# A change to a kernel

A Trainium2 kernel in raw Bass for eight cores. Each change is traced through the code before it is run; then its result is given, and at the end why.

## The inputs

From the reference program:

~~~python
D_MODEL = 1024
BATCH = 1
SEQ = 1024
DEPTH = 1
ATT_HEAD_DIM = 64
ATT_HEADS_PER_GROUP = 8
ATT_GROUPS = ((128, 1), (512, 4), (2048, 16))
ATT_N_HEADS = ATT_HEADS_PER_GROUP * len(ATT_GROUPS)
ATT_WIDTH = ATT_N_HEADS * ATT_HEAD_DIM
ATT_OUT_WIDTH = ATT_HEADS_PER_GROUP * ATT_HEAD_DIM
ATT_BLOCK = 128
ROPE_THETA = 500000.0
ROPE_DIM = ATT_HEAD_DIM // 4
HGRN_EXPAND = 128
HGRN_HEADS = D_MODEL // HGRN_EXPAND
HGRN_KEY_DIM = HGRN_EXPAND
HGRN_VAL_DIM = D_MODEL // HGRN_HEADS
HGRN_WIDTH = HGRN_HEADS * HGRN_KEY_DIM
HGRN_V_WIDTH = HGRN_HEADS * HGRN_VAL_DIM
HGRN_CHUNK = 64
N_BRANCH = 2
MIX_IN_WIDTH = 3 * ATT_WIDTH + 2 * HGRN_WIDTH + 2 * HGRN_V_WIDTH + N_BRANCH * D_MODEL
D_FF = 2816
PLE_DIM = 256
ALPHA = (2 * DEPTH) ** 0.25
BETA = (8 * DEPTH) ** -0.25
LN_EPS = 1e-5
RMS_EPS = 1e-6
kernel_name = "hybrid_dilated_attn_hgrn2_macaron_deepnorm"
_drawn_inputs = setup_inputs
def setup_inputs(seed: int = 0) -> dict:
    key = jax.random.key(seed)
    ks = jax.random.split(key, 24)
    f32 = jnp.float32
    def nrm(k, shape, scale):
        return jax.random.normal(k, shape, f32) * scale
    def gain(k, shape):
        return 1.0 + 0.05 * jax.random.normal(k, shape, f32)
    def bias(k, shape):
        return 0.02 * jax.random.normal(k, shape, f32)
    x = jax.random.normal(ks[0], (BATCH, SEQ, D_MODEL), f32)
    p = jax.random.normal(ks[1], (DEPTH, BATCH, SEQ, PLE_DIM), f32)
    start = jax.random.randint(ks[2], (BATCH, 1), 0, 4096, dtype=jnp.int32)
    positions = start + jnp.arange(SEQ, dtype=jnp.int32)[None, :]
    return {
        "x": x,
        "p": p,
        "positions": positions,
        "ffn1_w_in": nrm(ks[3], (DEPTH, D_MODEL, 2 * D_FF), D_MODEL ** -0.5),
        "ffn1_w_out": nrm(ks[4], (DEPTH, D_FF, D_MODEL), BETA * D_FF ** -0.5),
        "ln1_g": gain(ks[5], (DEPTH, D_MODEL)),
        "ln1_b": bias(ks[6], (DEPTH, D_MODEL)),
        "w_mix_in": nrm(ks[7], (DEPTH, D_MODEL, MIX_IN_WIDTH), D_MODEL ** -0.5),
        "hgrn_lb_logits": nrm(ks[8], (DEPTH + 1, HGRN_WIDTH), 0.5),
        "hgrn_norm_g": gain(ks[9], (DEPTH, HGRN_V_WIDTH)),
        "w_proj_attn": nrm(ks[10], (DEPTH, ATT_OUT_WIDTH, D_MODEL), ATT_OUT_WIDTH ** -0.5),
        "w_proj_hgrn": nrm(ks[11], (DEPTH, HGRN_V_WIDTH, D_MODEL), HGRN_V_WIDTH ** -0.5),
        "w_mix_out": nrm(ks[12], (DEPTH, D_MODEL, D_MODEL), BETA * D_MODEL ** -0.5),
        "ln2_g": gain(ks[13], (DEPTH, D_MODEL)),
        "ln2_b": bias(ks[14], (DEPTH, D_MODEL)),
        "ffn2_w_in": nrm(ks[15], (DEPTH, D_MODEL, 2 * D_FF), D_MODEL ** -0.5),
        "ffn2_w_out": nrm(ks[16], (DEPTH, D_FF, D_MODEL), BETA * D_FF ** -0.5),
        "ln3_g": gain(ks[17], (DEPTH, D_MODEL)),
        "ln3_b": bias(ks[18], (DEPTH, D_MODEL)),
        "ple_w_proj": nrm(ks[19], (DEPTH, PLE_DIM, D_MODEL), BETA * PLE_DIM ** -0.5),
        "ple_w_gate": nrm(ks[20], (DEPTH, D_MODEL, D_MODEL), D_MODEL ** -0.5),
    }
def setup_inputs(seed=0):
    import zlib
    import numpy as np
    out = dict(_drawn_inputs(seed))
    spreads = {}
    factors = {'hgrn_lb_logits': 6.108, 'hgrn_norm_g': 7.347, 'ln2_b': 2.962, 'ln3_b': 3.028}
    for name, (base, spread) in spreads.items():
        noise = np.random.default_rng([zlib.crc32(name.encode()), seed]).standard_normal(out[name].shape)
        drawn = base * np.exp(spread * noise) if base else spread * noise
        out[name] = __import__('jax').numpy.asarray(drawn.astype(out[name].dtype))
    for name, factor in factors.items():
        out[name] = (out[name] * factor).astype(out[name].dtype)
    return out
~~~

## The kernel

This version passes the check below. Parts that the changes do not touch are left out, as marked.

~~~python
import math
import numpy as np
import concourse.bass as bass
from concourse import mybir
from contextlib import ExitStack
F32 = mybir.dt.float32
F32R = mybir.dt.float32r
I32 = mybir.dt.int32
ACT = mybir.ActivationFunctionType
ALU = mybir.AluOpType
CORES = 8
P = 128
SEQ = 1024
OWN = SEQ // CORES
BEFORE = SEQ - OWN
DM = 1024
HALF = 512
KT = DM // P
# ... lines 19 to 25 left out
GROUPS = 3
PAIRS = 4
DH = 64
ATT_HEADS = 2 * PAIRS
ATT_OUT = ATT_HEADS * DH
ROPE_DIM = 16
ROPE_HALF = ROPE_DIM // 2
# ... lines 33 to 36 left out
PLE_DIM = 256
ROPE_COLS = SEQ + ROPE_HALF
F32_BYTES = 4
RAW_SLOTS = 4
# ... lines 41 to 46 left out
FIRST_UNIT = FILL_BASE - OUT_UNITS
RAW_BEFORE = 2 * FT // RAW_SLOTS
MORE_OUT = 6
RAW_RING = RAW_SLOTS + MORE_OUT
# ... lines 51 to 57 left out
class Weights:
    def __init__(self, nc, ctx, dram):
# ... lines 60 to 66 left out
        self.raw_ready = [ctx.enter_context(nc.semaphore(f"w_raw_ready{s}")) for s in range(RAW_SLOTS)]
        self.hi_ready = ctx.enter_context(nc.semaphore("w_hi_ready"))
        self.ready = ctx.enter_context(nc.semaphore("w_ready"))
        self.used = ctx.enter_context(nc.semaphore("w_used"))
    def raw_place(self, u):
        at = u - FIRST_UNIT
        if u >= ATT_BASE:
            s, use = u % RAW_SLOTS, RAW_BEFORE + STEP_USES + (u - ATT_BASE) // RAW_SLOTS
        elif at % RAW_RING < RAW_SLOTS:
            s, use = (FIRST_UNIT + at % RAW_RING) % RAW_SLOTS, RAW_BEFORE + at // RAW_RING
        else:
            s, use = at % RAW_RING - RAW_SLOTS, at // RAW_RING
# ... lines 79 to 83 left out
        place, arrived, _ = self.raw_place(u)
# ... lines 85 to 91 left out
        place, arrived, _ = self.raw_place(FIRST_UNIT + at)
        sp.dma_start(place, self.dram[unit, :, :]).then_inc(arrived, 16)
    def arrived(self, act, u):
        _, arrived, loads = self.raw_place(u)
# ... lines 96 to 119 left out
LN_TILES = ((0, 4), (4, 6), (6, 8))
LN_BANKS = (1, 3) * KT + (1, 3, 0, 2, 4, 5, 1, 3)
class LayerNorm:
    def __init__(self, nc, ctx, K, name, index, y):
        def sb(n, shape, dt=F32):
            return ctx.enter_context(nc.sbuf_tensor(f"{name}_{n}", shape, dt))
        def sem(n):
            return ctx.enter_context(nc.semaphore(f"{name}_ln_{n}"))
        self.K, self.index = K, index
# ... lines 129 to 133 left out
        self.cols = sb("cols", [P, 2, KT])
        self.step = Step(sem("step"))
# ... lines 136 to 138 left out
        self.low_ready = sem("low_even"), sem("low_odd")
    def loads(self, sp):
        sp.dma_start(self.cols[:, :, :], self.K.ln_cols_dram[self.index, :, :, :]).then_inc(self.loaded, 16)
    def statistics(self, dve, t):
# ... lines 143 to 147 left out
        ins.then_inc(self.step.sem, 1)
    def moments(self, dve, group):
        dve.wait_ge(self.step.sem, self.step.count)
# ... lines 151 to 170 left out
    def row_gpsimd(self, pool, t):
        acc = self.K.acc
        pool.wait_ge(self.scale_ready, self.group(t) + 1)
        pool.tensor_scalar(acc[:, t, :], acc[:, t, :], self.rstd[:, t:t + 1], self.shift[:, t:t + 1],
                           ALU.mult, ALU.add).then_inc(self.xn_ready, 1)
    def turn(self, pe, n):
        K, (first, last), k = self.K, LN_TILES[n // KT], n % KT
        if k == 0:
            pe.wait_ge(self.xn_ready, last)
        if LN_BANKS[n] in LN_BANKS[:n]:
            before = max(x for x in range(n) if LN_BANKS[x] == LN_BANKS[n])
            pe.wait_ge(self.y_ready, before + 1)
        for t in range(first, last):
            ins = pe.transpose(K.ps[LN_BANKS[n]][:, (t - first) * P:(t - first + 1) * P], K.acc[:, t, k * P:(k + 1) * P], K.ident[:, :])
        ins.then_inc(self.turned, 1)
    def part(self, n):
        first, last = LN_TILES[n // KT]
        return (slice(None), n % KT, slice(first * P, last * P))
    def width(self, n):
        first, last = LN_TILES[n // KT]
# ... lines 191 to 194 left out
    def wait_gained(self, eng, n):
        if n == 0:
            eng.wait_ge(self.loaded, 16)
        if n >= 4:
            eng.wait_ge(self.low_ready[n % 2], n // 2 - 1)
# ... lines 200 to 207 left out
    def low(self, eng, n):
# ... lines 209 to 211 left out
        eng.tensor_tensor(self.K.hT_lo[self.part(n)], self.y[:, n % 4, self.width(n)], self.K.hT_hi[self.part(n)].bitcast(F32),
                          ALU.subtract).then_inc(self.low_ready[n % 2], 1)
# ... lines 214 to 217 left out
HG_BLOCKS = 2
# ... lines 219 to 227 left out
STEP_USES = len([at for at in range(len(STEPS)) if at % RAW_RING == 0])
# ... lines 229 to 270 left out
def ffn_block(nc, K, name):
    W, ps, hT_hi, hT_lo, ident = K.W, K.ps, K.hT_hi, K.hT_lo, K.ident
    with ExitStack() as ctx:
        def sb(n, shape, dt=F32):
            return ctx.enter_context(nc.sbuf_tensor(f"{name}_{n}", shape, dt))
        def at(n, shape, place, dt=F32):
            return nc.alloc_sbuf_tensor_at(f"{name}_{n}", shape, dt, offset=place)
        def sem(n):
            return ctx.enter_context(nc.semaphore(f"{name}_{n}"))
# ... lines 280 to 345 left out
        sum_made, w_high, w_ready, product_done = sem("sum_made"), sem("w_high"), sem("w_ready"), sem("product_done")
        first_kept, p5_kept, p7_kept, left_silu, right_silu = (sem(n) for n in ("first_kept", "p5_kept", "p7_kept", "left_silu", "right_silu"))
        combined = sem("combined")
        right_step, g_left_made = sem("right_step"), sem("g_left_made")
        right_stored, left_stored = sem("right_stored"), sem("left_stored")
        g_in = [sem(f"g_in{s}") for s in range(G_SLOTS)]
# ... lines 352 to 358 stand in the diff
            return p + 3 if p < EARLY_PAIRS else 3 * p
        def c21_made(p):
            return p + 3 if p < EARLY_PAIRS else 3 * p + 1
        def sums_made(p):
# ... lines 363 to 480 left out
        def _(act):
# ... lines 482 to 598 left out
            for at in range(4, len(STEPS) + EARLY):
# ... lines 600 to 614 left out
                if at in FILL_KEPT:
# ... lines 616 to 619 left out
                    act.activation(rows[:, index * HALF:(index + 1) * HALF], ps[FILL_BANKS[block % 2]][:, :], ACT.Copy).then_inc(fill_free, 1)
        @block.gpsimd
        def _(pool):
            def sums(p):
# ... lines 624 to 628 left out
                pool.tensor_tensor(s1, u[:, left], u[:, right], ALU.add).then_inc(sum_made, 1)
# ... lines 630 to 637 left out
            def right_half(p):
# ... lines 639 to 641 left out
                pool.tensor_tensor(g_right, p5_sum[p % 2], p7_sum, ALU.add).then_inc(right_step, 1)
                pool.wait_ge(right_step, p57_made(p))
                pool.wait_ge(combined, u_made(p))
                pool.tensor_tensor(g_right, g_right, u_sum, ALU.add).then_inc(right_step, 1)
# ... lines 646 to 669 left out
        def _(dve):
# ... lines 671 to 700 left out
            def u_of(p):
# ... lines 702 to 706 left out
                dve.tensor_tensor(u_sum, bank(p, P6), first_sum[p % 2], ALU.add).then_inc(combined, 1)
            def c12(p):
# ... lines 709 to 714 left out
                dve.tensor_tensor(silu_right, bank(p, P3), u_sum, ALU.add).then_inc(combined, 1)
            def c21(p):
                made(dve, p, P4)
                dve.wait_ge(left_stored, 16 * p)
                dve.tensor_tensor(g_left, bank(p, P4), u_sum, ALU.add).then_inc(combined, 1)
# ... lines 720 to 722 left out
            def add_out(q):
                tiles = out_tiles(q, FT - 1)
                for t in tiles:
                    for c in range(2):
# ... lines 727 to 733 left out
                        dve.scalar_tensor_tensor(a, ps[out_bank(q, t, c)][:, :], 0.5, a, ALU.mult, ALU.add).then_inc(out_free, 1)
# ... lines 735 to 806 left out
        def _(pe):
# ... lines 808 to 866 left out
            def fill_step(at, n):
                if n == 0:
                    for low in L.low_ready:
                        pe.wait_ge(low, KT // 2)
                if n % 4 == 0:
                    if n < 8:
                        pe.wait_ge(out_free, 12)
                    else:
                        pe.wait_ge(fill_free, n // 4 - 1)
# ... lines 876 to 887 left out
class RopeTables:
    def __init__(self, nc, ctx, K, positions):
        def sb(n, shape, dt=F32):
            return ctx.enter_context(nc.sbuf_tensor(f"rope_{n}", shape, dt))
        self.K, self.positions, self.angle, self.x = K, positions, K.sin, K.cos
        self.turns = K.gates[:, 0:ROPE_COLS]
        self.cols, self.freq = sb("cols", [P, 2]), sb("freq", [P, ROPE_HALF])
        self.loaded, self.ready = ctx.enter_context(nc.semaphore("rope_loaded")), ctx.enter_context(nc.semaphore("rope_ready"))
        self.setup = Step(ctx.enter_context(nc.semaphore("rope_setup")))
    def loads(self, sp):
        sp.dma_start(self.positions[:, 0:SEQ], self.K.positions_dram.broadcast_to([P, SEQ])).then_inc(self.loaded, 16)
        sp.dma_start(self.positions[:, SEQ:ROPE_COLS], self.K.own_positions_dram).then_inc(self.loaded, 16)
        sp.dma_start(self.cols[:, :], self.K.rope_cols_dram).then_inc(self.loaded, 16)
        sp.dma_start(self.freq[:, :], self.K.rope_freq_dram.broadcast_to([P, ROPE_HALF])).then_inc(self.loaded, 16)
    def vector(self, dve, part):
        angle, turns, x, after = self.angle[:, :], self.turns, self.x[:, :], self.setup.after
# ... lines 904 to 914 left out
        if part == 2:
# ... lines 916 to 919 left out
            dve.tensor_scalar(by_slot, by_slot, self.cols[:, 1:2], None, ALU.mult).then_inc(self.ready, 1)
# ... lines 921 to 935 left out
class Piece:
    def __init__(self, unit, kind, index, first, width, part=None, parts=4):
        self.unit, self.kind, self.index, self.first, self.width, self.part = unit, kind, index, first, width, part
        self.opens = part in (None, 0)
        self.closes = part in (None, parts - 1)
        self.mark = self.bank_use = self.rope = None
def number_pieces(pieces):
    use = rope = 0
    for mark, p in enumerate(pieces):
        p.mark, p.bank_use = mark, use
# ... lines 946 to 952 left out
def spans(width):
    part = width // -(-width // HALF)
    return [(first, part) for first in range(0, width, part)]
def slab_pieces(unit, kind, index, parts=4):
    return [Piece(unit + q, kind, index, 0, OWN, q, parts) for q in range(parts)]
def project(pe, K, p, bank, third=None, tokens=None):
# ... lines 959 to 976 left out
KEY_SLOTS = [2 * OWN, 5 * OWN, SEQ]
PAIR_UNITS = [("k", 2), ("v", 2), ("k", 1), ("v", 1), ("k", 0), ("v", 0)]
# ... lines 979 to 981 left out
ATT_BASE = FILL_BASE + FILL_UNITS
ATT_UNITS = PAIRS * len(PAIR_UNITS) + 4 * (len(BETWEEN) + len(AT_END))
RES = 4
RES_Q = OWN // RES
OWN_KEYS = {0: 0, 1: 2 * P, 2: 3 * P}
SCORES_FULL, SCORES_RES = 4 * P, P + 7 * RES_Q
SCORES = SCORES_FULL + SCORES_RES
# ... lines 989 to 997 left out
def residue_slots(r, first, count):
    start = OWN + (RES - 1 - r) + RES * first
    return slice(start, start + RES * (count - 1) + 1, RES)
def v_tile_slots():
    tiles = {V_OWN[g]: (g, slice(0, OWN)) for g in range(GROUPS)}
    tiles[V_BEFORE] = (0, slice(OWN, 2 * OWN))
# ... lines 1004 to 1008 left out
def attention_schedule():
    pieces, order, turns = [], [], []
    unit = 0
    def next_unit():
        nonlocal unit
        order.append(("unit", unit))
        unit += 1
        return ATT_BASE + unit - 1
    def turn(*what):
        order.append(("turn", len(turns)))
        turns.append(what)
    def turn_probs(head):
        turn("probs", head, 0)
        turn("probs", head, 1)
    def add(piece):
        pieces.append(piece)
        order.append(("piece", piece))
    for i in range(PAIRS + 1):
        first, second = 2 * i - 2, 2 * i - 1
        if i < PAIRS:
            for x, (kind, g) in enumerate(PAIR_UNITS):
                u = next_unit()
                for n, (at, width) in enumerate(spans(KEY_SLOTS[g])):
                    add(Piece(u, kind, (i, g), at, width))
                    step = 2 * x + n
                    if i == 0 and 1 <= step <= GROUPS:
                        turn("q", step - 1)
                    if i and step == 0:
                        turn("v", i - 1, 3)
                        order.append(("scores", first))
                    if i and step == 1:
                        turn_probs(first)
                        order.append(("scores", second))
                    if i and step == 2:
                        order.append(("values", first))
                    if i and step == 3:
                        turn_probs(second)
                    if i and step == 4:
                        order.append(("values", second))
                    if step == 6:
                        turn("v", i, 0)
                        turn("v", i, 1)
                    if step == 8:
                        turn("v", i, 2)
            for kind, index in BETWEEN.get(i, []):
                for n in range(4):
                    add(slab_pieces(next_unit() - n, kind, index)[n])
        else:
            for n in range(4 * len(AT_END)):
                add(slab_pieces(next_unit() - n % 4, *AT_END[n // 4])[n % 4])
                if n == 1:
                    turn("v", i - 1, 3)
                    order.append(("scores", first))
                if n == 4:
                    turn_probs(first)
                    order.append(("scores", second))
                if n == 7:
                    order.append(("values", first))
                if n == 8:
                    turn_probs(second)
                if n == 11:
                    order.append(("values", second))
    return number_pieces(pieces), order, turns
def attention_block(nc, K):
    W, ps, ident = K.W, K.ps, K.ident
    MAIN, SCORE_FULL, SCORE_RES, TURN, OUT = (0, 1, 2), 3, 4, (5, 6), 7
    PIECES, ORDER, TURNS = attention_schedule()
# ... lines 1076 to 1078 left out
    turn_at = {what: t for t, what in enumerate(TURNS)}
    evacuated = {}
    for p in PIECES:
        evacuated[p.kind, p.index] = p.bank_use + 1
    with ExitStack() as ctx:
        def sb(n, shape, dt=F32):
            return ctx.enter_context(nc.sbuf_tensor(f"att_{n}", shape, dt))
        def sem(n):
            return ctx.enter_context(nc.semaphore(f"att_{n}"))
        cos, sin = K.cos, K.sin
        q_tok = K.gates[:, 0:GROUPS * ATT_OUT].rearrange("p (g c) -> p g c", g=GROUPS)
        qT = sb("qT", [P, GROUPS, PAIRS, OWN])
        q_cos, q_sin = sb("q_cos", [P, 2, ATT_HEADS, ROPE_HALF]), sb("q_sin", [P, 2, ATT_HEADS, ROPE_HALF])
        kT = [[sb(f"kT{s}_{g}", [P, KEY_SLOTS[g]]) for g in range(GROUPS)] for s in range(2)]
        vT = [K.acc[:, 2, 0:KEY_SLOTS[0]], K.acc[:, 2, KEY_SLOTS[0]:KEY_SLOTS[0] + KEY_SLOTS[1]], K.acc[:, 3, :]]
        V = K.acc[:, 0:2, :].rearrange("p s (t c) -> p (s t) c", c=P)
        mask = sb("mask", [P, SCORES])
        z, swapped = sb("z", [P, 2, HALF]), sb("swapped", [P, 2, HALF])
        prob = K.acc[:, 4:6, 0:SCORES]
        probT = K.acc[:, 6:8, 0:len(PROB_TILES) * P].rearrange("p s (t q) -> p s t q", q=P)
        row_max, neg_max = sb("row_max", [P, ATT_HEADS, 2]), sb("neg_max", [P, ATT_HEADS])
        row_sum, inv_sum = sb("row_sum", [P, ATT_HEADS]), sb("inv_sum", [P, ATT_HEADS])
        mask_ready = sem("mask_ready")
        main_done, main_free = sem("main_done"), sem("main_free")
        q_part, q_roped = sem("q_part"), sem("q_roped")
        z_swapped, rope_part, rope_done = sem("z_swapped"), sem("rope_part"), sem("rope_done")
# ... lines 1105 to 1111 stand in the diff
            for n in range(EARLY + RAW_SLOTS, ATT_UNITS + EARLY + RAW_SLOTS):
                W.load(sp, ATT_BASE, n)
        @block.scalar
        def _(act):
            def evacuate(p):
                if not p.closes:
                    return
                act.wait_ge(main_done, p.mark + 1)
                bank = ps[MAIN[p.bank_use % 3]]
# ... lines 1121 to 1132 left out
                act.activation(out, src, ACT.Copy).then_inc(main_free, 1)
# ... lines 1134 to 1138 left out
            for what, x in ORDER:
# ... lines 1140 to 1143 left out
                elif what == "scores":
                    act.wait_ge(negmax_done, x + 1)
                    s = prob[:, x % 2, :]
                    act.activation(s, s, ACT.Exp, bias=neg_max[:, x:x + 1], scale=ATT_SCALE, accum_out=row_sum[:, x:x + 1])\
                       .then_inc(exp_done, 1)
                elif what == "turn" and TURNS[x][0] == "q":
# ... lines 1150 to 1153 left out
                elif what == "turn" and TURNS[x][0] == "probs":
# ... lines 1155 to 1162 left out
                    else:
                        act.activation(probT[:, head % 2, 4:6, :], bank[:, 0:2 * P].rearrange("p (k q) -> p k q", k=2), ACT.Copy)
                        act.activation(probT[0:PROB_TILES[6], head % 2, 6, :], bank[0:PROB_TILES[6], 2 * P:3 * P], ACT.Copy)\
                           .then_inc(turn_free[x % 2], 1)
        @block.gpsimd
        def _(pool):
            def rotate_queries(g):
                heads = q_tok[:, g, :].rearrange("p (h d) -> p h d", d=DH)[:, :, 0:ROPE_DIM]
                halves = heads.rearrange("p h (two f) -> p two h f", two=2)
                steps = 4 * g
                def step(ins):
                    nonlocal steps
                    steps += 1
                    ins.then_inc(q_part, 1)
                for table, out in ((cos, q_cos), (sin, q_sin)):
                    by_token = table[:, SEQ:ROPE_COLS].unsqueeze(1).broadcast_to([P, ATT_HEADS, ROPE_HALF])
                    if g:
                        pool.wait_ge(q_roped, 2 * g)
                    for h in range(2):
                        ins = pool.tensor_tensor(out[:, h, :, :], halves[:, h, :, :], by_token, ALU.mult)
                        step(ins)
                pool.wait_ge(q_part, steps)
                pool.tensor_tensor(halves[:, 0, :, :], q_cos[:, 0, :, :], q_sin[:, 1, :, :], ALU.subtract).then_inc(q_roped, 1)
                pool.tensor_tensor(halves[:, 1, :, :], q_cos[:, 1, :, :], q_sin[:, 0, :, :], ALU.add).then_inc(q_roped, 1)
            for g in range(GROUPS):
                rotate_queries(g)
            for what, p in ORDER:
                if what != "piece" or p.rope is None:
                    continue
# ... lines 1192 to 1200 left out
                pool.tensor_tensor(kT[i % 2][g][:, toks], zp, sp_, ALU.add).then_inc(rope_done, 1)
        @block.vector
        def _(dve):
            def softmax_max(head):
# ... lines 1205 to 1207 left out
                for part, (bank, first, width) in enumerate(((SCORE_FULL, 0, SCORES_FULL), (SCORE_RES, SCORES_FULL, SCORES_RES))):
                    dve.tensor_tensor_reduce(prob[:, head % 2, first:first + width], ps[bank][:, 0:width],
                                             mask[:, first:first + width], 1.0, NEG, ALU.add, ALU.max,
                                             row_max[:, head, part:part + 1]).then_inc(score_free, 1)
                dve.wait_ge(score_free, 2 * head + 2)
                dve.tensor_scalar(neg_max[:, head:head + 1], row_max[:, head, 0:1], row_max[:, head, 1:2], -ATT_SCALE,
# ... lines 1214 to 1220 left out
            for what, x in ORDER:
                if what == "unit":
                    split(x + AHEAD)
                elif what == "piece" and x.rope is not None:
                    n = x.rope
                    dve.wait_ge(main_free, x.bank_use + 1)
# ... lines 1227 to 1231 left out
                elif what == "turn" and TURNS[x][0] == "v":
# ... lines 1233 to 1238 left out
                    for t in range(4):
                        rows = width_of(V_SLOTS[at + t][1])
                        if len(full) == 4:
                            if t:
                                continue
# ... lines 1244 to 1247 left out
                elif what == "values":
                    dve.wait_ge(exp_done, x + 1)
                    dve.reciprocal(inv_sum[:, x:x + 1], row_sum[:, x:x + 1]).then_inc(inv_done, 1)
                    dve.wait_ge(inv_done, x + 1)
                    dve.wait_ge(values_done, x + 1)
                    cols = slice(x * DH, (x + 1) * DH)
                    dve.tensor_scalar(K.att_out[:, cols], ps[OUT][:, cols], inv_sum[:, x:x + 1], None, ALU.mult).then_inc(out_read, 1)
        @block.tensor
        def _(pe):
            def piece(p):
                if p.opens and p.bank_use >= 3:
                    pe.wait_ge(main_free, p.bank_use - 2)
                project(pe, K, p, ps[MAIN[p.bank_use % 3]]).then_inc(main_done, 1)
            def scores(head):
                i, rows = head // 2, slice(head % 2 * DH, (head % 2 + 1) * DH)
                q, k = [qT[:, g, i, :] for g in range(GROUPS)], kT[i % 2]
                for g in range(GROUPS):
# ... lines 1265 to 1271 left out
                for g in (1, 2):
                    pe.matmul(full[:, OWN_KEYS[g]:OWN_KEYS[g] + P], q[g][rows, :], k[g][rows, 0:OWN], start=True, stop=True)
# ... lines 1274 to 1279 left out
            def turn(t):
                bank = ps[TURN[t % 2]]
                if t >= 2:
                    pe.wait_ge(turn_free[t % 2], t // 2)
                if TURNS[t][0] == "q":
                    g = TURNS[t][1]
                    pe.wait_ge(q_roped, 2 * g + 2)
                    for i in range(PAIRS):
                        ins = pe.transpose(bank[:, i * P:(i + 1) * P], q_tok[:, g, i * P:(i + 1) * P], ident[:, :])
                elif TURNS[t][0] == "probs":
                    _, head, part = TURNS[t]
                    pe.wait_ge(exp_done, head + 1)
                    for n in range(4 * part, min(4 * part + 4, len(PROB_TILES))):
                        width = PROB_TILES[n]
                        ins = pe.transpose(bank[0:width, n % 4 * P:(n % 4 + 1) * P], prob[:, head % 2, n * P:n * P + width], ident[:, :])
                else:
                    _, i, part = TURNS[t]
                    for n in range(4):
                        g, slots = V_SLOTS[4 * part + n]
                        pe.wait_ge(main_free, evacuated["v", (i, g)])
                        ins = pe.transpose(bank[0:width_of(slots), n * P:(n + 1) * P], vT[g][:, slots], ident[:, :])
                ins.then_inc(turn_done, 1)
            def values(head):
# ... lines 1303 to 1308 left out
                if head:
                    pe.wait_ge(out_read, head)
                cols = slice(head % 2 * DH, (head % 2 + 1) * DH)
                out = ps[OUT][:, head * DH:(head + 1) * DH]
                pT = probT[:, head % 2, :, :]
# ... lines 1314 to 1346 left out
VALUE_BLOCKS, ROUNDS, BLOCK_HEADS, ROUND_TILES = 2, 2, 4, 4
# ... lines 1348 to 1353 left out
def hgrn_schedule():
    pieces, order, turns = [], [], []
    level_at = {FIRST_LEVEL + LEVEL_PIECES * l: l - 1 for l in range(len(LEVELS) + 1)}
    def turn(*what):
        for part in range(2):
            order.append(("turn", len(turns)))
            turns.append((*what, part))
# ... lines 1361 to 1372 left out
    def whole(kind, index, parts, after=None):
# ... lines 1374 to 1404 left out
    def first_states(n):
        order.append(("state", n))
    def last_states(n):
        order.append(("state", BLOCK_HEADS + n))
        if n:
            order.append(("out", BLOCK_HEADS + n - 1))
    def last_out(n):
        if n == 0:
            order.append(("out", HEADS - 1))
    for stage in range(HEADS):
        order.append(("unit", unit))
        for first, width in spans(SEQ):
            p = Piece(HGRN_BASE + unit, "f", stage, first, width)
            pieces.append(p)
            for part in range(3):
                order.append(("third", (p, part)))
# ... lines 1421 to 1427 left out
    for block in range(ATT_BLOCKS):
        whole("att", block, ATT_TILES // 2, None if block else last_out)
    number_pieces(pieces)
    uses = {(p.kind, p.index, p.first): p.bank_use for p in pieces if p.closes}
    for p in pieces:
        p.bank_use = uses[p.kind, p.index, p.first]
    return pieces, order, turns
HGRN_MAIN = (0, 1, 2)
HGRN_BANKS = [HGRN_MAIN[n % 3] for n in range(2 * HEADS)] + [1, 2, 0, 7, 5, 6, 1, 2, 0, 5, 6, 1, 2, 0, 7, 5, 6, 0, 1, 2]
VALUE_USE = [2 * HEADS, 2 * HEADS + 9]
def attention_banks():
    pieces, _, _ = hgrn_schedule()
    return [HGRN_BANKS[p.bank_use] for p in pieces if p.kind == "att" and p.closes]
def hgrn_block(nc, K):
    W, ps, ident = K.W, K.ps, K.ident
    LEVEL, TURN, STATE = (3, 4), (5, 6), 7
    OUT = LEVEL
    PIECES, ORDER, TURNS = hgrn_schedule()
    DONE = last_marks(PIECES)
    turn_at = {what: t for t, what in enumerate(TURNS)}
    with ExitStack() as ctx:
        def sb(n, shape, dt=F32):
            return ctx.enter_context(nc.sbuf_tensor(f"hg_{n}", shape, dt))
        def sem(n):
            return ctx.enter_context(nc.semaphore(f"hg_{n}"))
# ... lines 1453 to 1457 left out
        aT_hi, aT_lo = sb("aT_hi", [P, ATT_TILES, OWN], F32R), sb("aT_lo", [P, ATT_TILES, OWN], F32R)
# ... lines 1459 to 1474 left out
        main_done, main_free = sem("main_done"), sem("main_free")
# ... lines 1476 to 1481 left out
        block = K.block
# ... lines 1483 to 1488 left out
        last_gate = next(p for p in PIECES if (p.kind, p.index, p.closes) == ("gate", GATE_BLOCKS + LATE_GATES - 1, True))
        @block.sync
        def _(sp):
# ... lines 1492 to 1495 left out
            sp.dma_start(K.pT[:, :, :], K.pT_dram).then_inc(K.norm_loaded, 16)
            sp.dma_start(K.cols[:, :, :, :], K.ln_cols_dram.rearrange("i p s k -> p i s k")).then_inc(K.norm_loaded, 16)
# ... lines 1498 to 1525 left out
        def _(act):
# ... lines 1527 to 1529 left out
            def evacuate(p):
# ... lines 1531 to 1535 left out
                if p.kind == "f":
                    if p.index:
                        act.wait_ge(f_made, 2 * (p.index - 1) + half + 1)
                    act.activation(sig[:, half, :], src, ACT.Sigmoid).then_inc(main_free, 1)
                elif p.kind == "i":
# ... lines 1541 to 1548 left out
                    if t == 0:
                        heads = slice(BLOCK_HEADS * p.index, BLOCK_HEADS * (p.index + 1))
                        act.activation(V_own[:, heads, :], src.rearrange("p (h v) -> p h v", h=BLOCK_HEADS), ACT.Copy).then_inc(main_free, 1)
                    else:
                        act.activation(V(p.index, t - 1), src, ACT.Copy, scale=tile_valid[:, t - 1:t]).then_inc(main_free, 1)
                elif p.kind == "gate":
                    act.activation(K.gates[:, p.index * HALF:(p.index + 1) * HALF], src, ACT.Sigmoid).then_inc(main_free, 1)
# ... lines 1556 to 1619 left out
        def _(dve):
            count = 0
            def step(ins):
# ... lines 1623 to 1626 left out
            def forget(p):
                h, half = p.index, p.first // HALF
                dve.wait_ge(main_free, p.bank_use + 1)
                args = one_minus_lb[:, h:h + 1], lb[:, h:h + 1], ALU.mult, ALU.add
                if half == 0:
# ... lines 1632 to 1634 left out
                    dve.tensor_scalar(F[:, 0:HALF - OWN], sig[:, 0, OWN:HALF], *args).then_inc(f_made, 1)
                else:
                    dve.tensor_scalar(F[:, HALF - OWN:BEFORE], sig[:, 1, :], *args).then_inc(f_made, 1)
# ... lines 1638 to 1640 left out
                    dve.tensor_tensor_scan(decay[:, 1:BEFORE + 1], F[:, :], zero[:, 0:1].broadcast_to([P, BEFORE]), 1.0,
                                           ALU.mult, ALU.add).then_inc(scanned, 1)
# ... lines 1643 to 1681 left out
            setup.after(dve, dve.tensor_scalar(one_minus_lb[:, :], lb[:, :], -1.0, 1.0, ALU.mult, ALU.add))
            for what, x in ORDER:
                if what == "split":
                    W.split_lo(dve, HGRN_BASE, x)
                elif what == "third" and x[0].kind == "f" and x[1] == 2:
                    forget(x[0])
                    if x[0].index == HEADS - 1 and x[0].first:
                        step(dve.tensor_scalar(keys[:, :], F_own[:, :], -1.0, 1.0, ALU.mult, ALU.add))
                        dve.wait_ge(hg_made, 1)
                        step(dve.tensor_tensor(block_products[2], pairs(1, 0), pairs(1, 1), ALU.mult))
                elif what == "diagonal":
                    for half in range(2):
                        dve.wait_ge(level_done, half + 1)
                        step(dve.tensor_tensor(att[:, 4 * half:4 * half + 4, :], ps[LEVEL[half]][:, :].rearrange("p (c t) -> p c t", c=4),
                                               ident[:, :].unsqueeze(1).broadcast_to([P, 4, P]), ALU.mult))
                    step(dve.tensor_tensor(Q[:, :], Q[:, :], F_own[:, :], ALU.mult))
# ... lines 1698 to 1700 left out
                elif what == "turn" and TURNS[x][0] == "att":
# ... lines 1702 to 1716 left out
        def _(pe):
            def run(p, part=None):
                bank = HGRN_BANKS[p.bank_use]
                if p.opens and part in (None, 0):
                    before = [n for n in range(p.bank_use) if HGRN_BANKS[n] == bank]
                    if before:
                        pe.wait_ge(main_free, before[-1] + 1)
                    elif bank in TURN:
                        b = TURN.index(bank)
                        pe.wait_ge(turn_free[b], len([t for t in range(len(TURNS)) if t % 2 == b]))
                    if bank == STATE and p.index:
                        pe.wait_ge(state_ready, BLOCK_HEADS)
                if p.kind == "i":
                    ins = values(p, ps[bank])
# ... lines 1731 to 1734 left out
            def values(p, bank):
                s, toks = ring_slot(p.unit), slice(p.first, p.first + OWN)
                m_hi, m_lo = (w[:, s, :].rearrange("p (h x n) -> p x h n", h=BLOCK_HEADS, x=2) for w in (W.hi, W.lo))
                pairs = [(K.hT_hi[:, 2 * p.part + x, toks], K.hT_lo[:, 2 * p.part + x, toks], m_hi[:, x, :, :], m_lo[:, x, :, :]) for x in range(2)]
                return product(pe, bank[:, :].rearrange("p (h n) -> p h n", h=BLOCK_HEADS), pairs, start=p.opens, stop=p.closes)
            def turn(t):
                what, h, part = TURNS[t]
                bank = ps[TURN[t % 2]]
                if t >= 2:
                    pe.wait_ge(turn_free[t % 2], t // 2)
                if what == "att":
                    src, tiles = K.att_out, range(ATT_TILES)
                elif what == "q":
                    pe.wait_ge(q_made, part + 1)
                    src, tiles = q_tok, range(4 * part, 4 * part + 4)
                else:
                    pe.wait_ge(k_made, h + 1)
                    src, tiles = k_dec, range(4 * part, min(4 * part + 4, TILES_BEFORE))
                for n in tiles:
                    ins = pe.transpose(bank[:, n % 4 * P:(n % 4 + 1) * P], src[:, n * P:(n + 1) * P], ident[:, :])
                ins.then_inc(turn_done, 1)
            for what, x in ORDER:
# ... lines 1757 to 1762 left out
                elif what == "turn":
                    turn(x)
# ... lines 1765 to 1781 left out
                elif what == "state":
# ... lines 1783 to 1785 left out
                    block, cols = x // BLOCK_HEADS, slice(x % BLOCK_HEADS * P, (x % BLOCK_HEADS + 1) * P)
                    pe.wait_ge(main_free, VALUE_USE[block] + TT)
# ... lines 1788 to 1801 left out
            pe.wait_ge(main_free, VALUE_USE[1] + TT)
# ... lines 1803 to 1818 left out
UNITS = TAIL_BASE + TAIL_UNITS
# ... lines 1820 to 1849 left out
def tail_block(nc, K, out):
# ... lines 1851 to 1857 left out
    with ExitStack() as ctx:
        def sb(n, shape, dt=F32):
            return ctx.enter_context(nc.sbuf_tensor(f"tail_{n}", shape, dt))
        def sem(n):
            return ctx.enter_context(nc.semaphore(f"tail_{n}"))
# ... lines 1863 to 1867 left out
        cols, pT = K.cols, K.pT
# ... lines 1869 to 1887 left out
        block = K.block
# ... lines 1889 to 1948 left out
        def _(act):
# ... lines 1950 to 1979 left out
            act.activation(pT_hi[:, :, :], pT[:, :, :], ACT.Copy).then_inc(pT_high, 1)
# ... lines 1981 to 2021 left out
        def _(pool):
# ... lines 2023 to 2025 left out
            pool.tensor_tensor(pT_lo[:, :, :], pT[:, :, :], pT_hi[:, :, :].bitcast(F32), ALU.subtract).then_inc(pT_ready, 1)
# ... lines 2027 to 2031 left out
        def _(dve):
# ... lines 2033 to 2075 left out
            for h in range(2):
# ... lines 2077 to 2079 left out
                dve.tensor_tensor(m[:, half(h)], m[:, half(h)], weighed[:, half(h)], ALU.add).then_inc(merged, 1)
# ... lines 2081 to 2109 left out
            for h in range(2):
# ... lines 2111 to 2113 left out
                dve.tensor_tensor(m[:, half(h)], gate[:, half(h)], ps[FINAL[h]][:, :], ALU.add).then_inc(final, 1)
        @block.tensor
        def _(pe):
# ... lines 2117 to 2146 left out
            def turn(bank, src, first, tiles, done):
                for n in range(tiles):
                    ins = pe.transpose(ps[bank][:, n * P:(n + 1) * P], src[:, (first + n) * P:(first + n + 1) * P], ident[:, :])
                ins.then_inc(done, 1)
# ... lines 2151 to 2220 left out
def decoder_layer(nc, drams, out):
    with ExitStack() as ctx:
        K = Core()
        K.ps = [ctx.enter_context(nc.psum_tensor(f"bank{b}", [P, HALF], F32)) for b in range(8)]
        def sb(n, shape, dt=F32):
            return ctx.enter_context(nc.sbuf_tensor(n, shape, dt))
        K.ident = sb("ident", [P, P])
        K.own_place = nc.sbuf_base
        K.own_h, K.att_out, K.hgrn_out, K.gates = sb("own_h", [P, DM]), sb("att_out", [P, ATT_OUT]), sb("hgrn_out", [P, DM]), sb("gates", [P, 2 * DM])
        assert nc.sbuf_base == K.own_place + (4 * DM + ATT_OUT) * F32_BYTES
        K.const_ready = ctx.enter_context(nc.semaphore("const_ready"))
        K.ident_dram, K.xT_dram, K.x_dram, K.pT_dram = drams["ident"], drams["xT"], drams["x"], drams["pT"]
        K.ln_cols_dram = drams["ln_cols"]
        K.positions_dram, K.own_positions_dram = drams["positions"], drams["own_positions"]
        K.rope_cols_dram, K.rope_freq_dram, K.att_mask_dram = drams["rope_cols"], drams["rope_freq"], drams["att_mask"]
        K.level_masks_dram, K.tile_valid_dram = drams["level_masks"], drams["tile_valid"]
        K.lb_logits_dram, K.norm_g_dram = drams["lb_logits"], drams["norm_g"]
        K.norm_g, K.norm_loaded = sb("norm_g", [P, HEADS]), ctx.enter_context(nc.semaphore("norm_loaded"))
        K.tail_hi_ready, K.tail_lo_ready, K.tail_lo_gpsimd = (ctx.enter_context(nc.semaphore(f"tail_{n}")) for n in ("hi_ready", "lo_ready", "lo_gpsimd"))
        K.hgrn_turned = ctx.enter_context(nc.semaphore("hgrn_turned"))
        K.ring_ready = [ctx.enter_context(nc.semaphore(f"ring_ready{s}")) for s in range(RING)]
        K.W = Weights(nc, ctx, drams["units"])
        K.acc_place = nc.sbuf_base
        K.acc = sb("acc", [P, TT, DM])
        K.g_rows = nc.dram_tensor("g_rows", [FT, P, SEQ], F32).ap()
        K.hg = K.hgrn_out
        h_place = nc.sbuf_base
        with nc.sbuf_tensor("hT_hi", [P, KT, SEQ], F32R) as K.hT_hi, nc.sbuf_tensor("hT_lo", [P, KT, SEQ], F32R) as K.hT_lo:
# ... lines 2249 to 2261 stand in the diff
    q, k = np.arange(P)[:, None], np.arange(P)[None, :]
    half = ROPE_DIM // 2
    freq = np.exp(np.float32(-math.log(ROPE_THETA)) * np.arange(half, dtype=np.float32) * np.float32(2.0 / ROPE_DIM))
    rope = np.zeros((P, 2), np.float32)
# ... lines 2266 to 2270 left out
    for m in LEVELS:
        t = np.concatenate([np.arange(b + m, b + 2 * m) for b in range(0, P, 2 * m)])[None, :]
        level.append((q // (2 * m) == t // (2 * m)) & (q % (2 * m) < m))
# ... lines 2274 to 2279 left out
def core_masks(core):
    start = core * OWN
    row = np.arange(P)
    r, q = row // RES_Q, row // RES_Q + RES * (row % RES_Q)
    seen = np.zeros((P, SCORES), bool)
# ... lines 2285 to 2290 left out
    before = (RES - 1 - r)[:, None] + RES * np.arange(SCORES_RES - P)[None, :]
# ... lines 2292 to 2297 left out
def kernel(**inputs):
# ... lines 2299 to 2303 left out
    def columns(w, first, n=P):
# ... lines 2305 to 2308 left out
    units = _np.empty((UNITS, P, DM), _np.float32)
# ... lines 2310 to 2312 left out
        units[at] = unit
# ... lines 2314 to 2316 left out
    gates = 3 * att + 4 * hgrn
    w_in, w_out = given["ffn1_w_in"][0], given["ffn1_w_out"][0]
    for step in [*range(FFN_STEPS), FFN_STEPS - 1]:
# ... lines 2320 to 2327 left out
    first = {"hg": 3 * att + 3 * hgrn, "q": 0, "gate": gates, "hq": 3 * att}
    def put_blocks(blocks):
        for kind, block in blocks:
# ... lines 2331 to 2333 left out
        for kind, group in PAIR_UNITS:
# ... lines 2335 to 2344 left out
    for block in range(ATT_BLOCKS):
# ... lines 2346 to 2350 left out
    for what, *index in tail_schedule():
        if what == "in":
            step, x = index
# ... lines 2354 to 2395 left out
~~~

## The check

Each version is built for the chip and then run in the instruction-level simulator with its race detector on. The run must end, and the outputs must be finite and agree with the reference within bounds. A version can fail by a data race, a semaphore race, a deadlock, NaN or inf, wrong values, a read of memory that it has not written, or a refusal by the build. The simulator fills memory that was never written with NaN and refuses most reads of bytes that still belong to an earlier tile.

## Change 1, to the kernel above

~~~diff
--- before.py
+++ after.py
@@ -352,7 +352,7 @@
         acc_ready, res_ready, out_free, fill_free = (sem(n) for n in ("acc_ready", "res_ready", "out_free", "fill_free"))
         L = LayerNorm(nc, ctx, K, name, 0, y)
         side = RopeTables(nc, ctx, K, positions)
-        block = ctx.enter_context(nc.Block())
+        block = K.block
         def u_made(p):
             return p + 1 if p < EARLY_PAIRS else 3 * p - 1
         def c12_made(p):
@@ -1105,7 +1105,7 @@
         score_done, score_free, negmax_done, exp_done = sem("score_done"), sem("score_free"), sem("negmax_done"), sem("exp_done")
         turn_done, turn_free = sem("turn_done"), [sem(f"turn_free{b}") for b in range(2)]
         values_done, inv_done, out_read = sem("values_done"), sem("inv_done"), sem("out_read")
-        block = ctx.enter_context(nc.Block())
+        block = K.block
         @block.sync
         def _(sp):
             sp.dma_start(mask[:, :], K.att_mask_dram).then_inc(mask_ready, 16)
@@ -2249,13 +2249,13 @@
             assert nc.sbuf_base == h_place + 2 * KT * SEQ * F32_BYTES
             K.h_place = h_place
             K.arena_place = nc.sbuf_base
+            K.block = ctx.enter_context(nc.Block())
             with nc.sbuf_tensor("cos", [P, ROPE_COLS], F32) as K.cos, nc.sbuf_tensor("sin", [P, ROPE_COLS], F32) as K.sin:
                 ffn_block(nc, K, "ffn1")
                 attention_block(nc, K)
             K.more_raw = [nc.alloc_sbuf_tensor_at(f"more_raw{n}", [P, SLOTS, DM], F32, offset=h_place + (SLOTS + n * KT) * SEQ * F32_BYTES)
                           for n in range(2)]
-            with nc.sbuf_tensor("pT", [P, PLE_DIM // P, OWN], F32) as K.pT, nc.sbuf_tensor("cols", [P, 3, 2, KT], F32) as K.cols, \
-                    nc.Block() as K.block:
+            with nc.sbuf_tensor("pT", [P, PLE_DIM // P, OWN], F32) as K.pT, nc.sbuf_tensor("cols", [P, 3, 2, KT], F32) as K.cols:
                 hgrn_block(nc, K)
                 tail_block(nc, K, out)
 def constants():
~~~

### Trace

1. The diff, in order.
 - `ffn_block`: `block = ctx.enter_context(nc.Block())` becomes `block = K.block`. The body of no engine changes.
 - `attention_block`: the same substitution, just before the SP body whose first line loads `mask`.
 - `decoder_layer`: `K.block` is entered once, before `cos` and `sin`, and the `nc.Block()` around `hgrn_block` and `tail_block` goes. FFN, attention, HGRN and tail now share one block. All eight banks, the arena behind `K.arena_place`, `K.gates`, `K.acc` and every per-phase semaphore are touched by the removed boundaries.

2. Does registering several bodies on one block work at all? `hgrn_block` and `tail_block` both use `block = K.block` in the passing version, so a second `@block.scalar` appends to that engine's stream. Each engine then runs FFN code followed directly by attention code. The Trainium skill's architecture page says that engines have their own instruction streams and synchronize only through semaphores. What remains between FFN and attention is therefore the explicit waits.

3. What does attention's Pool body wait for first? `rotate_queries(0)` is printed whole. With g = 0, `if g:` skips `pool.wait_ge(q_roped, 2 * g)`. The first four instructions are `pool.tensor_tensor(out[:, h, :, :], halves[:, h, :, :], by_token, ALU.mult)`, for cos h = 0, 1 and sin h = 0, 1. They read `halves`, a view of `q_tok = K.gates[:, 0:1536]`. The only wait after them is `pool.wait_ge(q_part, 4)`, on Pool's own increments. For g = 1 and g = 2 the waits are `q_roped` 2 and 4, again Pool's own.

4. Who writes `q_tok`? No printed line of attention's ACT body names it as an output. The query turn transposes `q_tok` as early as step 1 of pair 0, after only the first "k" piece, and `PAIR_UNITS` holds only k and v. So the queries are made earlier. FFN's ACT ends with `act.activation(rows[:, index * HALF:(index + 1) * HALF], ps[FILL_BANKS[block % 2]][:, :], ACT.Copy).then_inc(fill_free, 1)`, 512-column rows, which matches three 512-column groups. The binding of `rows` is on left-out lines 616 to 619, so that identity is inferred.

5. Could an earlier Pool wait in FFN cover those writes? `fill_step` starts with `pe.wait_ge(low, KT // 2)` for both parities of `L.low_ready`, so the fill comes after the last low half of the layer norm. Printed Pool work there is sums, right halves and `row_gpsimd`; the last waits on `scale_ready`, which precedes the fill. Lines 646 to 669 are left out, but no printed Pool line waits on `fill_free`. Attention's first Pool reads can run while ACT is still writing the query rows.

6. Does the PE side have its own gap? `piece(p)` waits on `main_free` only when `p.bank_use >= 3`. Uses 0, 1 and 2 open banks 0, 1 and 2 with no wait printed in `piece`; `project` is partly left out. FFN's `fill_step` waits `fill_free` to `n // 4 - 1`, so n = 8 asks 1 and n = 12 asks 2: the two most recent fill blocks are still unread when PE moves on. PE's order does not order ACT's reads. Which banks `FILL_BANKS` names is left out, so an overlap with 0 to 2 stays open.

7. Reused arena bytes: attention's buffers start where FFN's did, behind `sin`. `qT` takes 6,144 bytes, `q_cos` and `q_sin` 512 each, the two `kT` sets 15,360, so `mask` lies at 22,528 to 25,984 past that base. Its DMA is the first SP statement, without a wait. FFN tensors at that place are on left-out lines. The Pool writes to `q_cos` at 6,144 are equally unguarded against other engines' late FFN reads.

8. Attention to HGRN: `pT` takes 2 × 128 × 4 = 1,024 bytes at `K.arena_place`, the very bytes of `cos`. Attention's rope reads `cos` late; SP's lines before the `pT` load (1492 to 1495) are left out, so this is a second candidate only.

9. Semaphores: the FFN's are released when its `ExitStack` closes. Whether their numbers are reused unreset is not shown; HGRN and tail already live that way in one block, so it ranks low. Missing waits cannot create a cycle, and no new operand is illegal.

10. Weighing: the unguarded Pool access to `K.gates` and `q_cos` at the FFN boundary comes first, with bank and `mask` overlaps beside it. The race detector is expected to report unordered accesses; wrong queries would be a consequence of the same race.

Verdict before the run: it fails with a data race (chance of passing: 6 in 100).

### Result

The version failed with a data race.

~~~text
RaceCondition: Single-core race (core 0)
READ(gates) without proper synchronization with prior op WRITE(gates) which is Activation instruction #465, but this READ is only synchronized with Activation instructions through #462.
Prior Instruction I-1880 : ACT Activation wait:S[w_used]>=82 out=[dt.float32@gates_set:[[2048, 128], [1, 512]]] in=[dt.float32@bank6_set:[[512, 128], [1, 512]], 0, 1, 0] func=ActivationFunctionType.Copy  update:S[ffn1_fill_free]++1
Current Instruction I-7678 :  PL TensorTensor out=[dt.float32@att_q_cos_set:[[128, 128], [1, 64]]] in=[dt.float32@gates_set:[[2048, 128], [64, 8], [1, 8]], dt.float32@cos_set+1024:[[1032, 128], [0, 8], [1, 8]]] op=AluOpType.mult  update:S[att_q_part]++1
~~~

## Why change 1 failed

Another version passed the same check. Against the failing version (the hunks that bear on the fault; 6 others are left out):

~~~diff
--- before.py
+++ after.py
@@ -351,6 +351,7 @@
         g_in = [sem(f"g_in{s}") for s in range(G_SLOTS)]
         acc_ready, res_ready, out_free, fill_free = (sem(n) for n in ("acc_ready", "res_ready", "out_free", "fill_free"))
         L = LayerNorm(nc, ctx, K, name, 0, y)
+        K.fill_free, K.low_ready = fill_free, L.low_ready
         side = RopeTables(nc, ctx, K, positions)
         block = K.block
         def u_made(p):
@@ -1087,17 +1097,18 @@
             return ctx.enter_context(nc.semaphore(f"att_{n}"))
         cos, sin = K.cos, K.sin
         q_tok = K.gates[:, 0:GROUPS * ATT_OUT].rearrange("p (g c) -> p g c", g=GROUPS)
+        kT1 = [sb(f"kT1_{g}", [P, KEY_SLOTS[g]]) for g in range(GROUPS)]
+        q_cos, q_sin = sb("q_cos", [P, 2, ATT_HEADS, ROPE_HALF]), sb("q_sin", [P, 2, ATT_HEADS, ROPE_HALF])
+        row_max, neg_max = sb("row_max", [P, ATT_HEADS, 2]), sb("neg_max", [P, ATT_HEADS])
+        row_sum, inv_sum = sb("row_sum", [P, ATT_HEADS]), sb("inv_sum", [P, ATT_HEADS])
+        mask = sb("mask", [P, SCORES])
         qT = sb("qT", [P, GROUPS, PAIRS, OWN])
-        q_cos, q_sin = sb("q_cos", [P, 2, ATT_HEADS, ROPE_HALF]), sb("q_sin", [P, 2, ATT_HEADS, ROPE_HALF])
-        kT = [[sb(f"kT{s}_{g}", [P, KEY_SLOTS[g]]) for g in range(GROUPS)] for s in range(2)]
+        kT = [[sb(f"kT0_{g}", [P, KEY_SLOTS[g]]) for g in range(GROUPS)], kT1]
         vT = [K.acc[:, 2, 0:KEY_SLOTS[0]], K.acc[:, 2, KEY_SLOTS[0]:KEY_SLOTS[0] + KEY_SLOTS[1]], K.acc[:, 3, :]]
         V = K.acc[:, 0:2, :].rearrange("p s (t c) -> p (s t) c", c=P)
-        mask = sb("mask", [P, SCORES])
         z, swapped = sb("z", [P, 2, HALF]), sb("swapped", [P, 2, HALF])
         prob = K.acc[:, 4:6, 0:SCORES]
         probT = K.acc[:, 6:8, 0:len(PROB_TILES) * P].rearrange("p s (t q) -> p s t q", q=P)
-        row_max, neg_max = sb("row_max", [P, ATT_HEADS, 2]), sb("neg_max", [P, ATT_HEADS])
-        row_sum, inv_sum = sb("row_sum", [P, ATT_HEADS]), sb("inv_sum", [P, ATT_HEADS])
         mask_ready = sem("mask_ready")
         main_done, main_free = sem("main_done"), sem("main_free")
         q_part, q_roped = sem("q_part"), sem("q_roped")
@@ -1167,6 +1179,7 @@
         @block.gpsimd
         def _(pool):
             def rotate_queries(g):
+                pool.wait_ge(K.fill_free, HG_BLOCKS + g + 1)
                 heads = q_tok[:, g, :].rearrange("p (h d) -> p h d", d=DH)[:, :, 0:ROPE_DIM]
                 halves = heads.rearrange("p h (two f) -> p two h f", two=2)
                 steps = 4 * g
~~~

The message names the pair. The write is the FFN fill's `act.activation(rows[:, index * HALF:(index + 1) * HALF], ps[FILL_BANKS[block % 2]][:, :], ACT.Copy).then_inc(fill_free, 1)`, here 512 columns of `gates` from offset 0, read from bank 6. The read is attention's first Pool multiply into `q_cos`, for g = 0 and h = 0. `q_tok` is a view of `gates`, so both touch group 0's queries.

With g = 0 the `q_roped` wait is skipped, and `pool.wait_ge(q_part, steps)` comes after the reads and counts Pool's own work. Pool was ordered only through ACT #462; the write is #465. In the passing kernel FFN and attention each had their own `nc.Block()`. The diff changes nothing but the `nc.Block()` lines and the version before it passed, so the boundary between the FFN's and attention's blocks ordered this pair; its code is not printed.

The rule, from the skill's architecture page, is that engines run separate instruction streams and meet only through semaphores. The repair exports `fill_free` and adds `pool.wait_ge(K.fill_free, HG_BLOCKS + g + 1)`. `HG_BLOCKS` is 2, so groups 0, 1 and 2 wait for 3, 4 and 5; the two hg blocks likely come first. That orders write before read: a cure. A chip could be harmed too, since the same page calls unsynchronized access to the same memory a real hazard, so old bytes could be rotated as queries (not run).

The trace in hindsight. The forecast was right; steps 3 to 5 reached the reported pair. Step 4 is false in "after only the first "k" piece": `spans(1024)` gives two 512-wide pieces, and the first query turn follows the second. The rest of its inference, that `rows` lies in `gates`, rested on left-out lines and the message confirms it. Step 3's waits for later groups omit `q_part` at 8 and 12. Step 5 is false in "so the fill comes after the last low half of the layer norm": `KT // 2` is 4 per parity, while `LN_TILES` gives 24 parts, 12 per parity, so that wait covers only the first eight parts, tiles 0 to 3. For the same reason, that wait does not show that `scale_ready` for the later tiles precedes the fill. Step 7's sums recount correctly: `mask` at 22,528 to 25,984. Its overlap, step 6's banks and step 8's `pT` rested on left-out lines; the message settles only that one fill bank is 6, outside 0 to 2. The passing version moves `q_cos` and `mask`; no printed hunk adds a wait before the `mask` load or for step 6's first three pieces, but six hunks are left out.

To carry over. When two phases are merged into one block, list for each engine its first reads of buffers that another engine filled in the earlier phase, and find before each a wait that covers that write, on the writer's semaphore or on that of an engine that has itself waited for it.
